# A change to a kernel

A Trainium2 kernel in raw Bass. Each change is traced through the code before it is run; then its result is given, and at the end why.

## The inputs

From the reference program:

~~~python
D_MODEL = 1024
BATCH = 1
SEQ = 512
DEPTH = 2
CHUNK = 64
RMS_EPS = 1e-6
S5_WIDTH = 512
S5_GROUP_CH = 16
S5_GROUPS = S5_WIDTH // S5_GROUP_CH
S5_STATE = 64
ML_HEADS = 4
ML_HEAD_DIM = 128
ML_WIDTH = ML_HEADS * ML_HEAD_DIM
ML_CONV = 4
AB_IN = S5_WIDTH + 3 * ML_WIDTH
AB_OUT = S5_WIDTH + ML_WIDTH
SWA_Q_HEADS = 16
SWA_KV_HEADS = 2
SWA_GROUP = SWA_Q_HEADS // SWA_KV_HEADS
SWA_HEAD_DIM = 64
SWA_WINDOW = 128
SWA_WIN_CHUNKS = SWA_WINDOW // CHUNK
SWA_QKV = (SWA_Q_HEADS + 2 * SWA_KV_HEADS) * SWA_HEAD_DIM
N_REL_BUCKETS = 32
REL_MAX_DIST = 128
D_FF = 2816
FFN_CONV = 3
N_EVEN = (DEPTH + 1) // 2
N_ODD = DEPTH // 2
kernel_name = 'hybrid_s5_mlstm_swa_convffn'
~~~

The reference program's inputs, by name, type and shape:

~~~text
x: float32 [1, 512, 1024]
rel_bias: float32 [32, 16]
norm_mix_g: float32 [2, 1024]
norm_ffn_g: float32 [2, 1024]
norm_final_g: float32 [1024]
ffn_w_up: float32 [2, 1024, 5632]
ffn_conv_w: float32 [2, 3, 2816]
ffn_conv_b: float32 [2, 2816]
ffn_w_down: float32 [2, 2816, 1024]
ab_w_in: float32 [1, 1024, 2048]
s5_log_dt: float32 [1, 32]
s5_a_re: float32 [1, 32, 64]
s5_a_im: float32 [1, 32, 64]
s5_b_re: float32 [1, 32, 64, 16]
s5_b_im: float32 [1, 32, 64, 16]
s5_c_re: float32 [1, 32, 16, 64]
s5_c_im: float32 [1, 32, 16, 64]
s5_d: float32 [1, 512]
s5_w_glu: float32 [1, 512, 512]
ml_conv_w: float32 [1, 4, 512]
ml_conv_b: float32 [1, 512]
ml_w_q: float32 [1, 4, 128, 128]
ml_w_k: float32 [1, 4, 128, 128]
ml_w_gates: float32 [1, 1536, 8]
ml_b_gates: float32 [1, 8]
ml_norm_g: float32 [1, 512]
ab_w_out: float32 [1, 1024, 1024]
swa_w_qkv: float32 [1, 1024, 1280]
swa_b_qkv: float32 [1, 1280]
swa_sinks: float32 [1, 16]
swa_w_o: float32 [1, 1024, 1024]
~~~

## The kernel

This version passes the check below. Parts that the changes do not touch are left out, as marked.

~~~python
from contextlib import ExitStack
import numpy as np
import concourse.bass as bass
from concourse import mybir
P = 128
SEQ = 512
DM = 1024
KB = DM // P
D_FF = 2816
FJ = D_FF // P
HEADS = 4
SB = SEQ // P
GROUPS, GCH, STATE = 32, 16, 64
PAIRS = GROUPS // 2
# ... lines 15 to 20 stand in the diff
EPS = 1e-6
DEN_SCALE = EPS * P / DM
NUM_BANK = (6, 0, 6, 0)
EXPM_LOG = 10
T_IN, T_QK = 0, 12
T_O = 13
# ... lines 27 to 37 left out
O_IN, O_O, O_GLU, O_OUT = 0, 12, 16, 20
O_UP = [28, 98]
O_DN = [O_UP[0] + 2 * FJ, O_UP[1] + 2 * FJ]
O_QKV = O_DN[0] + KB
O_WO = O_QKV + NQKV
assert O_WO + KB == O_UP[1]
RAWS, RING = 2, 4
IN_BANK = (0, 1, 2, 3, 4, 5, 6, 0, 1, 2, 3, 0, 1, 2, 3, 0)
# ... lines 46 to 67 left out
class Steps:
    def __init__(self, sem):
        self.sem, self.n, self.i, self.per = sem, 0, None, 0
    def up(self, ins):
        ins.then_inc(self.sem, 1)
        self.n += 1
# ... lines 74 to 80 left out
def build(nc, wstream, xT, params, bc, consts, band, outT, u_scratch):
# ... lines 82 to 84 left out
    def sem(name):
        return ctx.enter_context(nc.semaphore(name))
    top = [nc.sbuf_base + (-nc.sbuf_base) % 64]
    def at(name, shape, offset, dt=f32):
        return nc.alloc_sbuf_tensor_at(name, shape, dt, offset=offset)
# ... lines 90 to 102 left out
    ident, tri = con[:, 0, :], con[:, 1, :]
    ones = sb("ones", [P, P])
# ... lines 105 to 107 left out
    ssum_at = top[0]
# ... lines 109 to 111 left out
    def col(name, j=0, parts=P):
        o = COLS[name][0] + j
        return prm[0:parts, o:o + 1]
    def cols(name, parts=P):
        o, n = COLS[name]
        return prm[0:parts, o:o + n]
    base = top[0]
    end = nc.sbuf_usable_end
# ... lines 120 to 134 left out
    (ff, gg, qT, kT, uc, uperm, xchi, xclo, sigo, xs, ksb) = plan(
        ("ff", F4, f32), ("gg", F4, f32), ("qT", [P, HEADS, SEQ], f32), ("kT", [P, HEADS, SEQ], f32),
        ("uc", [P, GROUPS, NCH], f32), ("uperm", [P, 4, SEQ], f32),
        ("xchi", [P, 4, SEQ], f32r), ("xclo", [P, 4, SEQ], f32r), ("sigo", [P, 4, SEQ], f32),
        ("xs", [P, 2, PAIRS, NCH], f32), ("ksb", [P, GROUPS, GCH], f32))
    gg_at = base + size(F4)
    m1_at = base + 2 * size(F4)
    v_at = m1_at + 3 * 8192
    xc_at = v_at + 8192
# ... lines 144 to 147 left out
    xin = at("xin", [P, KB, SEQ], m1_at)
    m1re = at("m1re", F2, xc_at)
    m1im = at("m1im", F2, xc_at + 8192)
    ga = at("ga", [P, 4, SEQ], m1_at)
    ysb = at("ysb", [P, 2, CH, 8, GCH], m1_at + 8192)
    vT = at("vT", [P, HEADS, SEQ], v_at)
    hsq = at("hsq", [P, SEQ], v_at)
# ... lines 155 to 161 stand in the diff
    hb = at("hb", [P, 2, SEQ], xc_at + 8192 + 4096)
    cdiag = at("cdiag", [P, 2, PAIRS, 2, GCH], sigo_at + 4096)
    nmrow = at("nmrow", [HEADS, SEQ], ssum_at - 4096)
    emrow = at("emrow", [32 + HEADS, SEQ], ssum_at - 2048)
    g8 = at("g8", [104, SEQ], ssum_at)
    tail = sigo_at + 8192 + size([P, 2, PAIRS, NCH]) + 2048
# ... lines 168 to 183 stand in the diff
        ("aq", [P, 8, SEQ], f32), ("akd", [P, 2, WIN + SEQ], f32), ("avT", [P, WIN + SEQ], f32),
        ("vwin", [P, NC, P], f32), ("bandsb", [P, 8, P], f32), ("sbuf2", [P, 2, 4, KW], f32),
        ("pbuf", [P, 4, 4, KW], f32), ("ptb", [P, 2, SEQ], f32), ("ohi", [P, 8, SEQ], f32r),
        ("olo", [P, 8, SEQ], f32r), ("st", [P, 4, 3, 4], f32))
    assert base + 5 * 16384 + 4096 <= h_at
    outb = at("outb", [P, KB, SEQ], xn_at)
    bank = [ctx.enter_context(nc.psum_tensor(f"bank{b}", [P, SEQ], f32)) for b in range(8)]
# ... lines 191 to 195 left out
    out_freed = sem("out_freed")
    params_in, con_in, bc_in, band_in = sem("params_in"), sem("con_in"), sem("bc_in"), sem("band_in")
# ... lines 198 to 201 left out
    mean_done, rstd_done, rms_done = sem("mean_done"), sem("rstd_done"), sem("rms_done")
    xhi_done, xlo_done = sem("xhi_done"), sem("xlo_done")
    dve_step, act_step, pool_step = sem("dve_step"), sem("act_step"), sem("pool_step")
# ... lines 205 to 212 left out
    dt_done, g_built, lam_sq = sem("dt_done"), sem("g_built"), sem("lam_sq")
    k_ready, k_copied, k_final, toep_clear, toep_built = (sem(n) for n in (
        "k_ready", "k_copied", "k_final", "toep_clear", "toep_built"))
    m1_ready, m1_copied = sem("m1_ready"), sem("m1_copied")
    s5in_ready, s5in_copied, scan_done = sem("s5in_ready"), sem("s5in_copied"), sem("scan_done")
    qk_ready, gates_ready, gates_copied, fsel_ready = (sem(n) for n in (
# ... lines 219 to 223 left out
    nmb_ready, emb_ready, e_done, sc_ready, w_done, w_used = (sem(n) for n in (
        "nmb_ready", "emb_ready", "e_done", "sc_ready", "w_done", "w_used"))
# ... lines 226 to 231 left out
    x_back, cdiag_set = sem("x_back"), sem("cdiag_set")
    g0_done, g_mid, q_done, q_evac, k_evac, f_done = (sem(n) for n in (
# ... lines 234 to 240 stand in the diff
        "asc_ready", "asc_read", "asc_done", "aexp_done", "anorm_done", "apt_ready", "apt_copied", "ao_ready"))
    asum_inv = sem("asum_inv")
# ... lines 243 to 245 left out
    HALF = [slice(0, SEQ // 2), slice(SEQ // 2, SEQ)]
# ... lines 247 to 259 left out
    def _(sp):
        pairs_of = wstream[0:T_END - 1].rearrange("(r s) p f -> r s p f", s=RAWS)
        sp.dma_start(prm[:, 0:KB], params[:, 0:KB]).then_inc(gain_in, 16)
        for k in range(KB):
            sp.dma_start(xin[:, k, :], xT[:, k, :]).then_inc(x_in[k], 16)
            if k < 4:
                part = slice(512 * (k % 2), 512 * (k % 2) + 512)
                sp.dma_start(raw[:, k // 2, part], wstream[k // 2][:, part]).then_inc(
# ... lines 268 to 270 left out
        for t in (2, 3):
            for k in range(2):
                part = slice(512 * k, 512 * k + 512)
# ... lines 274 to 298 left out
        def gather(s):
            src = u_scratch.rearrange("m (g i) s c -> i (m g) s c", i=GCH)[:, :, CH - 1 - s, :]
# ... lines 301 to 329 left out
        for k in range(8):
            part, ms = HALF[k // 4], slice(2 * (k % 4), 2 * (k % 4) + 2)
# ... lines 332 to 335 left out
    def _(pool):
        steps = Steps(pool_step)
        G = nc.gpsimd
        def do(ins):
            steps.up(ins)
        def settle():
            pool.wait_ge(pool_step, steps.value())
# ... lines 343 to 362 left out
        W, M, PP, Tt, Uu, C = (sm[:, k:k + 4, :].rearrange("p (r k) j -> p r (k j)", r=2)
                               for k in (2, 6, 10, 14, 18, 22))
        pole, turning = slice(0, PAIRS), slice(PAIRS, 2 * PAIRS)
        def tt(o, a, b, op):
            do(G.tensor_tensor(o, a, b, op))
        def ts(o, a, s1, op0, s2=None, op1=ALU.bypass):
            if s2 is None:
                do(G.tensor_scalar(o, a, s1, None, op0))
            else:
                do(G.tensor_scalar(o, a, s1, s2, op0, op1))
        def both(ap):
            return ap.unsqueeze(1).to_broadcast([P, 2] + list(ap.shape)[1:])
        def product(a, b0, b1, t=Tt, u=Uu):
            tt(t, a, both(b0), ALU.mult)
            tt(u, a, both(b1), ALU.mult)
            settle()
# ... lines 379 to 384 left out
        G.tensor_tensor(den, Tt[:, 0, pole], Tt[:, 1, pole], ALU.add).then_inc(lam_sq, 1)
# ... lines 386 to 404 left out
        for k in range(EXPM_LOG + 1):
            tt(M[:, 0, :], Tt[:, 0, :], Uu[:, 1, :], ALU.subtract)
            tt(M[:, 1, :], Tt[:, 1, :], Uu[:, 0, :], ALU.add)
            settle()
            if k < EXPM_LOG:
                ts(C[:, 0, :], M[:, 0, :], 2.0, ALU.add)
                tt(Uu, M, both(M[:, 1, :]), ALU.mult)
# ... lines 412 to 419 stand in the diff
        tt(Cp[:, 1, :], Tp[:, 1, :], Up[:, 0, :], ALU.add)
        pool.wait_ge(s5_recip, 1)
        settle()
        tt(Pp, Cp, both(den), ALU.mult)
        settle()
        T5 = ptmp[:, 0:2, :].rearrange("p r (a b) -> p r a b", b=GCH)
        U5 = ptmp[:, 2:4, :].rearrange("p r (a b) -> p r a b", b=GCH)
        BB = bcp[:, 0:2, :].rearrange("p r (a b) -> p r a b", b=GCH)
        def wide(ap):
            return ap.unsqueeze(1).unsqueeze(3).to_broadcast([P, 2, PAIRS, GCH])
        def g_step(s, src, br, bi, last=None):
            tt(T5, src, wide(br), ALU.mult)
            tt(U5, src, wide(bi), ALU.mult)
            settle()
            tt(gg[:, 0, :, s * GCH:(s + 1) * GCH], T5[:, 0], U5[:, 1], ALU.subtract)
            ins = G.tensor_tensor(gg[:, 1, :, s * GCH:(s + 1) * GCH], T5[:, 1], U5[:, 0], ALU.add)
            steps.up(ins) if last is None else ins.then_inc(last, 1)
# ... lines 437 to 450 stand in the diff
            settle()
            tt(qq[:, 0, n:2 * n, :], Tq[:, 0, 0:n, :], Uq[:, 1, 0:n, :], ALU.subtract)
            ins = G.tensor_tensor(qq[:, 1, n:2 * n, :], Tq[:, 1, 0:n, :], Uq[:, 0, 0:n, :], ALU.add)
            ins.then_inc(q_done, 1) if n == 4 else steps.up(ins)
            if n < 4:
# ... lines 456 to 473 stand in the diff
        settle()
        ts(Uz[:, 0, :], Uz[:, 0, :], -0.5, ALU.mult, 1.5, ALU.add)
# ... lines 476 to 533 stand in the diff
        for w in range(2 * NC):
            p4 = pbuf[:, w % 4, :, 0:KW - 1]
            pool.wait_ge(asum_inv, w + 1)
            G.tensor_tensor(p4, p4, st[:, w % 4, 2, :].unsqueeze(2).to_broadcast([P, 4, P]),
# ... lines 538 to 542 left out
    def _(act):
        steps = Steps(act_step)
        A = nc.scalar.activation
        def split_hi(t, i=0, per=0):
            act.wait_ge(raw_in[t % RAWS], i * (8 * per) + 16 * (t // RAWS + 1))
            if t >= RING:
                wait_tile_used(act, (t - RING, i, per) if per else t - RING)
            A(whi[:, t % RING, :], raw[:, t % RAWS, :], ACT.Copy).then_inc(hi_done, 1)
        def square(src, n, slot, i=0, per=0):
            if n >= 2:
                act.wait_ge(acc_done, i * per + n - 1)
            A(sq[:, slot, :], src, ACT.Square).then_inc(sq_done, 1)
        def last_factor():
            act.wait_ge(out_freed, O_DN[1])
            for hf in range(2):
# ... lines 558 to 566 left out
                A(rstd[:, HALF[hf]], rstd[:, HALF[hf]], ACT.Exp, scale=-0.5).then_inc(half_factor, 1)
        def row_factor(n):
            act.preload_act_table_set("natural_log_exp_and_others")
            act.wait_ge(mean_done, n + 1)
# ... lines 571 to 574 left out
            A(rstd[:, :], rstd[:, :], ACT.Exp, scale=-0.5).then_inc(rstd_done, 1)
# ... lines 576 to 578 left out
        for k in range(KB):
            act.wait_ge(x_in[k], 16)
            A(xhi[:, k, :], xin[:, k, :], ACT.Copy, scale=col("g_mix0", k)).then_inc(xhi_done, 1)
            t, part = k // 2, slice(512 * (k % 2), 512 * (k % 2) + 512)
            act.wait_ge(raw_in[t % RAWS] if k % 2 else half_in[t], 16 * (t // RAWS + 1) if k % 2 else 16)
            A(whi[:, t, part], raw[:, t % RAWS, part], ACT.Copy).then_inc(hi_done if k % 2 else half_hi, 1)
            if k == 0:
                act.wait_ge(params_in, 16)
                A(sm[:, 39, :], cols("ldt"), ACT.Exp).then_inc(dt_done, 1)
        for m in range(KB):
# ... lines 589 to 594 stand in the diff
                m = t - 5
                act.wait_ge(mconv_done, m + 1)
# ... lines 597 to 600 left out
                A(xchi[:, m, :], xcf[:, :], ACT.Copy).then_inc(xchi_done, 1)
        act.wait_ge(c_negated, 1)
        act.wait_ge(pads_set, 1)
        for f in range(2):
            r = slice(STATE * f, STATE * f + STATE)
            A(cdiag[r, :, :, f, :], bcp[r, 2:4, :].rearrange("p r (j i) -> p r j i", i=GCH),
              ACT.Copy).then_inc(cdiag_set, 1)
        split_hi(T_QK + 2)
        for hd in range(HEADS):
            act.wait_ge(qk_ready, hd + 1)
            A(qT[:, hd, :], bank[QK_BANK[hd]][:, :], ACT.Copy).then_inc(q_evac, 1)
        split_hi(T_QK + 3)
        for hd in range(HEADS):
            act.wait_ge(qk_ready, HEADS + hd + 1)
            A(kT[:, hd, :], bank[QK_BANK[hd]][:, :], ACT.Copy).then_inc(k_evac, 1)
        split_hi(T_QK + RING)
        for b in range(8):
            act.wait_ge(m1_ready, b + 1)
            dst = (m1re if b < 4 else m1im)[:, 4 * (b % 4):4 * (b % 4) + 4, :]
            A(dst, bank[4 + b % 4][:, :].rearrange("p (j q) -> p j q", q=P), ACT.Copy).then_inc(m1_copied, 1)
        act.wait_ge(k_ready, 1)
        A(kt[:, :], bank[3][:, :], ACT.Copy).then_inc(kt_copied, 1)
        for r in range(2):
# ... lines 624 to 627 left out
            ins.then_inc(s5in_copied, 1)
        for hd in range(HEADS):
            act.wait_ge(vtok_ready, hd + 1)
            A(vtok[:, hd, :, :], bank[4 + hd][:, :].rearrange("p (s v) -> p s v", v=P),
              ACT.Copy).then_inc(vtok_copied, 1)
        act.preload_act_table_set("natural_log_exp_and_others")
        act.wait_ge(fsel_ready, 1)
        A(lf[:, :], bank[1][0:HEADS, :], ACT.Abs).then_inc(absf_done, 1)
        act.wait_ge(absf_done, 1)
# ... lines 637 to 647 stand in the diff
                act.wait_ge(w_done, SB * (hd - 1) + s + 1)
            A(ebuf[:, E_AT[s]:E_AT[s] + E_WIDTH[s]], bank[2][:, P * s:], ACT.Exp, bias=acol[:, s, hd:hd + 1]).then_inc(e_done, 1)
        def head_squares(hd):
            act.wait_ge(w_used, SB * (hd + 1))
# ... lines 652 to 656 left out
            A(dsq[:, hd % 2, :], bank[NUM_BANK[hd] + 1][:, :], ACT.Square, scale=DEN_SCALE ** 0.5).then_inc(dsq_done, 1)
        def head_factor(hd):
            act.wait_ge(hms_added, hd + 1)
            steps.up(A(dsq[:, hd % 2, :], dsq[:, hd % 2, :], ACT.Ln, scale=float(DM // P)))
            act.wait_ge(act_step, steps.value())
            A(dsq[:, hd % 2, :], dsq[:, hd % 2, :], ACT.Exp, scale=-0.5).then_inc(hfac_done, 1)
        def head_hi(hd):
            act.wait_ge(o_scaled, hd + 1)
            A(xhi[:, 4 + hd, :], hb[:, hd % 2, :], ACT.Copy).then_inc(ybhi_done, 1)
        def s5_output(q):
            act.wait_ge(y_ready, q + 1)
            A(ysb[:, q // 2, :, 4 * (q % 2):4 * (q % 2) + 4, :].rearrange("p t j i -> p j t i"),
              bank[6 + q % 2][:, :].rearrange("p (j t i) -> p j t i", t=CH, i=GCH), ACT.Copy).then_inc(y_copied, 1)
        def s5_gelu(half):
            for k in range(2):
                act.wait_ge(yt_ready, 2 * half + k + 1)
                A(ga[:, 2 * half:2 * half + 2, 256 * k:256 * k + 256].rearrange("p f (t c) -> p t f c", c=NCH),
                  bank[2 + k][:, :].rearrange("p (t f c) -> p t f c", f=2, c=NCH),
                  ACT.Gelu_apprx_tanh).then_inc(gelu_done, 1)
            act.wait_ge(gelu_done, 2 * half + 2)
            for m in (2 * half, 2 * half + 1):
                A(xhi[:, m, :], ga[:, m, :], ACT.Copy).then_inc(gahi_done, 1)
# ... lines 679 to 685 stand in the diff
        act.preload_act_table_set("natural_log_exp_and_others")
        for hd in range(HEADS):
# ... lines 688 to 694 left out
            if hd + 1 < HEADS:
                decay(hd + 1, 2)
# ... lines 697 to 702 stand in the diff
        s5_output(1)
        head_factor(HEADS - 1)
# ... lines 705 to 713 left out
        def gated_hi(m):
            act.wait_ge(out_freed, O_GLU + m + 1)
            A(xhi[:, m, :], yaf[:, m, :], ACT.Copy).then_inc(yahi_done, 1)
# ... lines 717 to 725 left out
        def residual_squares(splits, o0, n, g):
            for m in range(KB):
                if m < KB - 1 and splits[m]:
                    split_hi(splits[m])
                if m == KB - 1 and n == 1:
                    for b in range(KB - 1):
                        act.wait_ge(x_free, b + 1)
                        A(xhi[:, b, :], h[:, b, :], ACT.Copy, scale=col(g, b)).then_inc(xhi_done, 1)
                act.wait_ge(out_freed, o0 + m + 1)
                if m == KB - 1 or n == 3:
                    A(xhi[:, m, :], h[:, m, :], ACT.Copy, scale=col(g, m)).then_inc(xhi_done, 1)
                square(h[:, m, :], KB * n + m, m % 2)
            split_hi(splits[-1])
        def mlp(l):
# ... lines 740 to 750 left out
            def down(i, last):
                for s in range(12):
                    if not (last and s >= 8):
                        split_hi(d0 + s + RING, i, 12)
                    if s % 3 == 2 and not (last and s == 11):
# ... lines 756 to 758 left out
                        if l == 0:
                            o = COLS["g_mix1"][0] + m
                            A(xhi[:, i * 4 + m, :], h[:, i * 4 + m, :], ACT.Copy,
                              scale=prm[:, bass.ds(i * 4 + o, 1)]).then_inc(xhi_done, 1)
# ... lines 763 to 809 left out
    def _(dve):
        steps = Steps(dve_step)
        V = nc.vector
        def settle():
            dve.wait_ge(dve_step, steps.value())
        def split_lo(t, i=0, per=0):
            dve.wait_ge(hi_done, i * per + (t + 1))
            V.tensor_tensor(wlo[:, t % RING, :], raw[:, t % RAWS, :], whi[:, t % RING, :].bitcast(f32),
                            ALU.subtract).then_inc(lo_done, 1)
# ... lines 819 to 824 left out
        for k in range(KB):
            dve.wait_ge(x_in[k], 16)
            dve.wait_ge(xhi_done, k + 1)
            V.scalar_tensor_tensor(out=xlo[:, k, :], in0=xin[:, k, :], scalar=col("g_mix0", k),
                                   in1=xhi[:, k, :].bitcast(f32), op0=ALU.mult,
                                   op1=ALU.subtract).then_inc(xlo_done, 1)
            t, part = k // 2, slice(512 * (k % 2), 512 * (k % 2) + 512)
            dve.wait_ge(hi_done if k % 2 else half_hi, t + 1)
            V.tensor_tensor(wlo[:, t, part], raw[:, t % RAWS, part], whi[:, t, part].bitcast(f32),
                            ALU.subtract).then_inc(lo_done if k % 2 else half_lo, 1)
# ... lines 835 to 845 left out
        V.reciprocal(sm[:, 26, :], sm[:, 26, :]).then_inc(s5_recip, 1)
# ... lines 847 to 849 left out
        def wide(ap):
            return ap.unsqueeze(1).unsqueeze(3).to_broadcast([P, 2, PAIRS, GCH])
        t5, u5 = gtmp, bank[5][:, :].rearrange("p (r j i) -> p r j i", r=2, i=GCH)
        qp = bank[4][:, 0:2 * SUP * PAIRS].rearrange("p (r k j) -> p r k j", r=2, j=PAIRS)
        def g_step(s):
            steps.up(V.tensor_tensor(t5[:, :, :, :], gg[:, :, :, 0:GCH], wide(qp[:, 0, s - 1, :]), ALU.mult))
            steps.up(V.tensor_tensor(u5, gg[:, :, :, 0:GCH], wide(qp[:, 1, s - 1, :]), ALU.mult))
            settle()
            part = slice(s * GCH, (s + 1) * GCH)
            steps.up(V.tensor_tensor(gg[:, 0, :, part], t5[:, 0], u5[:, 1], ALU.subtract))
            V.tensor_tensor(gg[:, 1, :, part], t5[:, 1], u5[:, 0], ALU.add).then_inc(g_mid, 1)
            settle()
# ... lines 862 to 881 stand in the diff
            wait_tile_used(dve, T_O + m)
            V.tensor_tensor(sigo[:, m, :], bank[IN_BANK[O_O + m]][:, :], rstd[:, :], ALU.mult).then_inc(out_freed, 1)
        def conv_lo(m):
            dve.wait_ge(xchi_done, m + 1)
            V.tensor_tensor(xclo[:, m, :], xcf[:, :], xchi[:, m, :].bitcast(f32),
                            ALU.subtract).then_inc(xclo_done, 1)
        for t in range(12):
# ... lines 889 to 892 left out
            src = bank[IN_BANK[t]]
            m = t % 4
            if t < 4:
                V.tensor_tensor(uperm[:, m, :].rearrange("p (s c) -> p c s", s=CH),
                                src[:, :].rearrange("p (c s) -> p c s", s=CH),
                                rstd[:, :].rearrange("p (c s) -> p c s", s=CH), ALU.mult).then_inc(out_freed, 1)
            elif t < 8:
                if m:
                    dve.wait_ge(mconv_done, m)
                V.tensor_tensor(xpad[:, 3:], src[:, :], rstd[:, :], ALU.mult).then_inc(out_freed, 1)
# ... lines 903 to 917 left out
            else:
                if m == 0:
                    dve.wait_ge(u_saved, 16)
                if m == 3:
                    split_lo(T_QK + 1)
                    split_lo(T_QK + 2)
                    wait_tile_used(dve, t)
                V.tensor_tensor(vT[:, m, :], src[:, :], rstd[:, :], ALU.mult).then_inc(out_freed, 1)
            if t == 8:
                conv_lo(3)
# ... lines 928 to 950 stand in the diff
        dve.wait_ge(fsel_ready, 2)
        steps.up(V.tensor_tensor(arow[:, :], bank[0][0:HEADS, :], fcum[:, :], ALU.subtract))
        settle()
        steps.up(V.tensor_tensor_scan(lf[:, :], arow[:, :], arow[:, :], 0.0, ALU.max, ALU.max))
        settle()
# ... lines 956 to 978 stand in the diff
            dve.wait_ge(e_done, k + 1)
            diag = ebuf[:, E_AT[s]:E_AT[s] + P]
            steps.up(V.scalar_tensor_tensor(out=diag, in0=diag, scalar=1.0, in1=tri, op0=ALU.min, op1=ALU.mult))
# ... lines 982 to 1004 left out
            V.tensor_tensor(hb[:, hd % 2, :], hb[:, hd % 2, :], dsq[:, hd % 2, :], ALU.mult).then_inc(o_scaled, 1)
        def head_lo(hd):
# ... lines 1007 to 1017 stand in the diff
                weights(SB * hd + 1)
# ... lines 1019 to 1026 stand in the diff
            if hd + 1 < HEADS:
                weights(SB * (hd + 1))
            if hd:
                head_sum(hd - 1)
        head_gate(HEADS - 1)
        head_scale(HEADS - 2)
# ... lines 1033 to 1036 left out
        for m in range(4):
            dve.wait_ge(gahi_done, m + 1)
            V.tensor_tensor(xlo[:, m, :], ga[:, m, :], xhi[:, m, :].bitcast(f32),
                            ALU.subtract).then_inc(galo_done, 1)
        def gated_lo(m):
            dve.wait_ge(yahi_done, m + 1)
            V.tensor_tensor(xlo[:, m, :], yaf[:, m, :], xhi[:, m, :].bitcast(f32),
                            ALU.subtract).then_inc(ya_done, 1)
        def gated(m):
            dve.wait_ge(glusig_done, m + 1)
            V.tensor_tensor(yaf[:, m, :].rearrange("p (c s) -> p c s", s=CH),
                            ga[:, m, :].rearrange("p (s c) -> p c s", s=CH),
                            gsig[:, m, :].rearrange("p (s c) -> p c s", s=CH), ALU.mult).then_inc(out_freed, 1)
# ... lines 1050 to 1146 left out
        def qkv_tile(m):
            wait_tile_used(dve, T_QKV + m)
            src = bank[(O_QKV + m) % 4]
# ... lines 1150 to 1163 left out
            dst = avT[:, WIN:] if m == 1 else aq[:, m - 2, :]
# ... lines 1165 to 1167 left out
        def scores(w):
            pair, part = w // 2, w % 2
# ... lines 1170 to 1189 left out
        def item_lo(v):
            part = slice(256 * (v % 2), 256 * (v % 2) + 256)
# ... lines 1192 to 1230 left out
    def _(pe):
# ... lines 1232 to 1237 left out
        def product(t, o, i=0, per=0, fresh=None, frees=False):
            pe.wait_ge(lo_done, i * per + (t + 1))
            if o >= 4:
                pe.wait_ge(out_freed, i * per + (o - 3))
            for b in range(KB):
                if fresh is not None:
                    pe.wait_ge(fresh[0], fresh[1] + b + 1)
                ins = block3(bank[o % 4][:, :], t % RING, b, xhi[:, b, :], xlo[:, b, :], b == 0, b == KB - 1)
                if frees and b < KB - 1:
                    ins.then_inc(x_free, 1)
            ins.then_inc(tile_used, 1)
# ... lines 1249 to 1254 left out
        for _ in range(12):
# ... lines 1256 to 1265 left out
        def project(t, o):
            pe.wait_ge(lo_done, t + 1)
            need = max([k + 1 for k in range(o) if IN_BANK[k] == IN_BANK[o]] + [0])
            if need:
                pe.wait_ge(out_freed, need)
            for b in range(KB):
                ins = block3(bank[IN_BANK[o]][:, :], t % RING, b, xhi[:, b, :], xlo[:, b, :],
                             b == 0, b == KB - 1)
            ins.then_inc(tile_used, 1)
# ... lines 1275 to 1286 left out
        pe.wait_ge(k_evac, 1)
        project(T_O, O_O)
        def s5_in_turned(b):
# ... lines 1290 to 1292 left out
                ins = transpose(bank[4 + b % 4][:, k * P:(k + 1) * P],
                                (gre if b < 4 else gim)[:, 4 * (b % 4) + k, :], P)
# ... lines 1295 to 1302 stand in the diff
        for k in range(12):
            q = k % 4
            ins = MM(bank[0][32 * q:32 * q + 8, :], cols("wg")[:, 8 * k:8 * k + 8],
                     (qT, kT, vT)[k % 3][:, k // 3, :], start=k < 4, stop=k >= 8)
        ins.then_inc(gates_ready, 1)
# ... lines 1308 to 1317 left out
        ins.then_inc(k_ready, 1)
        pe.wait_ge(m1_copied, 8)
        pe.wait_ge(u_back, 16 * CH)
# ... lines 1321 to 1326 left out
        for hd in range(HEADS):
            pe.wait_ge(s5in_copied, 1 + hd // 2)
            for s in range(SB):
                ins = transpose(bank[4 + hd][:, s * P:(s + 1) * P], vT[:, hd, s * P:(s + 1) * P], P)
# ... lines 1331 to 1345 stand in the diff
            ins = transpose(bank[4][:, s * HEADS:(s + 1) * HEADS], arow[:, s * P:(s + 1) * P], HEADS)
        ins.then_inc(acol_ready, 1)
        def broadcast_max(hd):
            if hd:
                pe.wait_ge(e_done, SB * hd)
            MM(bank[2][:, :], ident[0:HEADS, hd:hd + 1].to_broadcast([HEADS, P]), nmrow[:, :],
# ... lines 1352 to 1382 left out
        def s5_transposes(half):
            pe.wait_ge(y_copied, 2 * half + 2)
            for k in range(2):
                if half:
                    pe.wait_ge(gelu_done, k + 1)
                for t in range(4 * k, 4 * k + 4):
                    src = ysb[:, half, t, :, :].rearrange("p j i -> p (j i)")
                    ins = transpose(bank[2 + k][:, (t % 4) * P:(t % 4 + 1) * P], src, P)
                ins.then_inc(yt_ready, 1)
        pe.wait_ge(out_freed, O_O + 2)
# ... lines 1393 to 1397 left out
        pe.wait_ge(k_copied, 1)
        pe.wait_ge(emrow_done, 1)
        for hd in range(HEADS):
            for s in range(SB):
# ... lines 1402 to 1410 left out
                MM(bank[NUM_BANK[hd] + 1][:, P * s:], ones[:, :], w, start=s == 0, stop=s == SB - 1).then_inc(w_used, 1)
# ... lines 1412 to 1417 left out
                if s == 2 and hd:
                    mean_square(hd - 1)
# ... lines 1420 to 1427 stand in the diff
        s5_output(1)
        mean_square(HEADS - 1)
# ... lines 1430 to 1533 left out
        def item_scores(w):
            pair, part = w // 2, w % 2
# ... lines 1536 to 1555 left out
        def item_out(v):
            pair, part = v // 2, v % 2
# ... lines 1558 to 1620 left out
def kernel(**inputs):
# ... lines 1622 to 1638 left out
    def mlp(l):
        up = _tiles(a["ffn_w_up"][l])
# ... lines 1641 to 1643 left out
        for w in _tiles(a["ffn_w_down"][l]):
            for k0, k1 in ((0, 8), (8, 15), (15, FJ)):
                part = w[:, k0 * P:k1 * P]
# ... lines 1647 to 1699 left out
    u_scratch = nc.dram_tensor("u_scratch", (4, P, CH, NCH), dt, kind="Internal").ap()
# ... lines 1701 to 1704 left out
~~~

## The check

Each version is built for the chip and then run in the instruction-level simulator with its race detector on. The run must end, and the outputs must be finite and agree with the reference within bounds. A version can fail by a data race, a semaphore race, a deadlock, NaN or inf, wrong values, a read of memory that it has not written, or a refusal by the build. The simulator fills memory that was never written with NaN and refuses most reads of bytes that still belong to an earlier tile.

## Change 1, to the kernel above

~~~diff
--- before.py
+++ after.py
@@ -15,6 +15,7 @@
 CH = P // GCH
 NCH = SEQ // CH
 SUP = 8
+HALF_CH = NCH // 2
 QH, AHD, WIN = 16, 64, 64
 NC = SEQ // WIN
 KW = 2 * WIN + 1
@@ -155,7 +156,7 @@
     dsq = at("dsq", [P, 2, SEQ], v_at + 2048)
     vtok = at("vtok", [P, HEADS, SB, P], xc_at)
     yaf = at("yaf", [P, 4, SEQ], xc_at)
-    kt = at("kt", [P, SEQ], gg_at + 12288)
+    lf = at("lf", [HEADS, SEQ], xc_at + 8192)
     arow = at("arow", [HEADS, SEQ], xc_at + 8192 + 4096)
     fcum = at("fcum", [HEADS, SEQ], xc_at + 8192 + 6144)
     wbuf = at("wbuf", [P, 2, SEQ], xc_at + 8192)
@@ -168,16 +169,16 @@
     bcp, xpad, cacc, xcf, ptmp, sm, qq, acol, turn = plan(
         ("bcp", [P, 4, PAIRS * GCH], f32), ("xpad", [P, 3 + SEQ], f32), ("cacc", [P, SEQ], f32),
         ("xcf", [P, SEQ], f32), ("ptmp", [P, 4, 256], f32), ("sm", [P, 40, PAIRS], f32),
-        ("qq", [P, 2, SUP, PAIRS], f32), ("acol", [P, SB, HEADS], f32),
-        ("turn", [P, 2, PAIRS, NCH], f32), start=tail)
+        ("qq", [P, 2, SUP, 2 * PAIRS], f32), ("acol", [P, SB, HEADS], f32),
+        ("turn", [P, 2, PAIRS, HALF_CH], f32), start=tail)
     pt_at = tail + 4096 + 2112 + 2 * 2048
     ebuf = at("ebuf", [P, sum(E_WIDTH)], tail + 4096)
-    tprod = at("tprod", [P, 2, PAIRS // 2, NCH], gg_at)
-    uprod = at("uprod", [P, 2, PAIRS // 2, NCH], gg_at + 4096)
-    skipb = at("skipb", [GCH, SEQ], gg_at + 14336)
-    radius = at("radius", [P, PAIRS, NCH], gg_at + 8192)
+    tprod = at("tprod", [P, 2, PAIRS, HALF_CH], gg_at)
+    uprod = at("uprod", [P, 2, PAIRS, HALF_CH], gg_at + 4096)
+    xr = at("xr", [P, 2, 2, PAIRS, HALF_CH], gg_at + 8192)
+    kt = at("kt", [P, SEQ], tail + 4096)
+    skipb = at("skipb", [GCH, SEQ], ssum_at - 2048)
     rtmp = at("rtmp", [P, 2, 2, PAIRS, GCH], tail + 4096 + 2112)
-    lf = at("lf", [HEADS, SEQ], tail + 4096)
     fre, fim = ff[:, 0, :, :], ff[:, 1, :, :]
     gre, gim = gg[:, 0, :, :], gg[:, 1, :, :]
     (aq, akd, avT, vwin, bandsb, sbuf2, pbuf, ptb, ohi, olo, st) = plan(
@@ -234,7 +235,9 @@
         "g0_done", "g_mid", "q_done", "q_evac", "k_evac", "f_done"))
     kt_copied, kt_ready = sem("kt_copied"), sem("kt_ready")
     c_negated, f_last = sem("c_negated"), sem("f_last")
-    radius_set, turned, turned_scan = sem("radius_set"), sem("turned"), sem("turned_scan")
+    radius_done, radius_set, min_done = sem("radius_done"), sem("radius_set"), sem("min_done")
+    turned, turned_scan, carry_done, skip_set = (sem(n) for n in (
+        "turned", "turned_scan", "carry_done", "skip_set"))
     kdup_in = sem("kdup_in")
     qkv_done, vwin_ready, vwin_copied = sem("qkv_done"), sem("vwin_ready"), sem("vwin_copied")
     asc_ready, asc_read, asc_done, aexp_done, anorm_done, apt_ready, apt_copied, ao_ready = (sem(n) for n in (
@@ -412,8 +415,8 @@
                 settle()
                 tt(Tt, M, both(C[:, 0, :]), ALU.mult)
                 settle()
-        ts(qq[:, 0, 0, :], M[:, 0, pole], 1.0, ALU.add)
-        ts(qq[:, 1, 0, :], M[:, 1, pole], 1.0, ALU.mult)
+        ts(qq[:, 0, 0, :], M[:, 0, :], 1.0, ALU.add)
+        ts(qq[:, 1, 0, :], M[:, 1, :], 1.0, ALU.mult)
         Tp, Up, Cp, Pp = (x[:, :, pole] for x in (Tt, Uu, C, PP))
         product(M[:, :, pole], lr, ni, Tp, Up)
         tt(Cp[:, 0, :], Tp[:, 0, :], Up[:, 1, :], ALU.subtract)
@@ -437,14 +440,12 @@
             if last is None:
                 settle()
         pool.wait_ge(bc_in, 16)
-        neg = bcp[:, 3, :]
-        G.tensor_scalar(neg, neg, -1.0, None, ALU.mult).then_inc(c_negated, 1)
         g_step(0, BB, Pp[:, 0, :], Pp[:, 1, :], g0_done)
-        Tq, Uq = (ptmp[:, k:k + 2, 0:4 * PAIRS].rearrange("p r (a b) -> p r a b", b=PAIRS) for k in (0, 2))
+        Tq, Uq = (ptmp[:, k:k + 2, 0:8 * PAIRS].rearrange("p r (a b) -> p r a b", b=2 * PAIRS) for k in (0, 2))
         pool.wait_ge(g0_done, 1)
         settle()
         for n in (1, 2, 4):
-            q_re, q_im = (qq[:, r, n - 1, :].unsqueeze(1).unsqueeze(1).to_broadcast([P, 2, n, PAIRS])
+            q_re, q_im = (qq[:, r, n - 1, :].unsqueeze(1).unsqueeze(1).to_broadcast([P, 2, n, 2 * PAIRS])
                           for r in range(2))
             tt(Tq[:, :, 0:n, :], qq[:, :, 0:n, :], q_re, ALU.mult)
             tt(Uq[:, :, 0:n, :], qq[:, :, 0:n, :], q_im, ALU.mult)
@@ -456,18 +457,11 @@
                 settle()
         pool.wait_ge(q_done, 1)
         settle()
-        for s in range(4, CH):
-            g_step(s, gg[:, :, :, 0:GCH], qq[:, 0, s - 1, :], qq[:, 1, s - 1, :], g_built)
-            pool.wait_ge(g_built, s - 3)
-            settle()
-        Z, Tz, Uz = M[:, :, turning], Tt[:, :, turning], Uu[:, :, turning]
-        ts(Z[:, 0, :], Z[:, 0, :], 1.0, ALU.add)
-        settle()
-        for _ in range(3):
-            product(Z, Z[:, 0, :], Z[:, 1, :], Tz, Uz)
-            tt(Z[:, 0, :], Tz[:, 0, :], Uz[:, 1, :], ALU.subtract)
-            tt(Z[:, 1, :], Tz[:, 1, :], Uz[:, 0, :], ALU.add)
-            settle()
+        for s in range(5, CH):
+            g_step(s, gg[:, :, :, 0:GCH], qq[:, 0, s - 1, pole], qq[:, 1, s - 1, pole], g_built)
+            pool.wait_ge(g_built, s - 4)
+            settle()
+        Z, Tz, Uz, radii = qq[:, :, CH - 1, turning], Tt[:, :, turning], Uu[:, :, turning], C[:, 0, turning]
         tt(Tz, Z, Z, ALU.mult)
         settle()
         tt(Uz[:, 0, :], Tz[:, 0, :], Tz[:, 1, :], ALU.add)
@@ -476,58 +470,65 @@
         settle()
         tt(turn[:, :, :, 0], Z, both(Uz[:, 0, :]), ALU.mult)
         settle()
-        tt(Tz, turn[:, :, :, 0], qq[:, :, CH - 1, :], ALU.mult)
-        settle()
-        tt(C[:, 0, turning], Tz[:, 0, :], Tz[:, 1, :], ALU.add)
+        tt(Tz, turn[:, :, :, 0], qq[:, :, CH - 1, pole], ALU.mult)
+        settle()
+        G.tensor_tensor(radii, Tz[:, 0, :], Tz[:, 1, :], ALU.add).then_inc(radius_done, 1)
         n = 1
-        while n < NCH:
-            m = min(n, GCH)
-            Tn, Un = (ptmp[:, k:k + 2, 0:m * PAIRS].rearrange("p r (a b) -> p r a b", b=m) for k in (0, 2))
-            t_re, t_im = (turn[:, r:r + 1, :, n - 1:n].to_broadcast([P, 2, PAIRS, m]) for r in range(2))
-            for o in range(0, n, m):
-                tt(Tn, turn[:, :, :, o:o + m], t_re, ALU.mult)
-                tt(Un, turn[:, :, :, o:o + m], t_im, ALU.mult)
-                settle()
-                tt(turn[:, 0, :, n + o:n + o + m], Tn[:, 0], Un[:, 1], ALU.subtract)
-                tt(turn[:, 1, :, n + o:n + o + m], Tn[:, 1], Un[:, 0], ALU.add)
-                settle()
+        while n < HALF_CH:
+            Tn, Un = (ptmp[:, k:k + 2, 0:n * PAIRS].rearrange("p r (a b) -> p r a b", b=n) for k in (0, 2))
+            t_re, t_im = (turn[:, r:r + 1, :, n - 1:n].to_broadcast([P, 2, PAIRS, n]) for r in range(2))
+            tt(Tn, turn[:, :, :, 0:n], t_re, ALU.mult)
+            tt(Un, turn[:, :, :, 0:n], t_im, ALU.mult)
+            settle()
+            tt(turn[:, 0, :, n:2 * n], Tn[:, 0], Un[:, 1], ALU.subtract)
+            tt(turn[:, 1, :, n:2 * n], Tn[:, 1], Un[:, 0], ALU.add)
+            settle()
             n *= 2
+        jump = PP[:, :, turning]
+        pool.wait_ge(radius_done, 1)
+        tt(jump, turn[:, :, :, HALF_CH - 1], both(radii), ALU.mult)
+        CC = bcp[:, 2:4, :].rearrange("p r (a b) -> p r a b", b=GCH)
+        pool.wait_ge(c_negated, 1)
+        pool.wait_ge(mean_done, 1)
+        pool.wait_ge(g_mid, 4)
+        for s in (6, 7):
+            tt(T5, CC, wide(qq[:, 0, s, pole]), ALU.mult)
+            tt(U5, CC, wide(qq[:, 1, s, pole]), ALU.mult)
+            settle()
+            slot = slice(s * GCH, (s + 1) * GCH)
+            tt(ff[:, 0, :, slot], T5[:, 0], U5[:, 1], ALU.add)
+            G.tensor_tensor(ff[:, 1, :, slot], T5[:, 1], U5[:, 0], ALU.subtract).then_inc(f_last, 1)
+            pool.wait_ge(f_last, s - 5)
+            settle()
+        G.tensor_tensor(skipb[:, :].rearrange("p (g i) -> p g i", i=GCH),
+                        ident[0:GCH, 0:GCH].unsqueeze(1).to_broadcast([GCH, GROUPS, GCH]),
+                        cols("ddiag", GCH).unsqueeze(2).to_broadcast([GCH, GROUPS, GCH]),
+                        ALU.mult).then_inc(skip_set, 1)
+        def turned_by(dst, src, back):
+            tt(tprod[:, :, :, :], src, turn[:, 0:1, :, :].to_broadcast([P, 2, PAIRS, HALF_CH]), ALU.mult)
+            tt(uprod[:, :, :, :], src, turn[:, 1:2, :, :].to_broadcast([P, 2, PAIRS, HALF_CH]), ALU.mult)
+            settle()
+            tt(dst[:, 0], tprod[:, 0], uprod[:, 1], ALU.add if back else ALU.subtract)
+            return G.tensor_tensor(dst[:, 1], tprod[:, 1], uprod[:, 0], ALU.subtract if back else ALU.add)
+        part = [xs[:, :, :, HALF_CH * b:HALF_CH * (b + 1)] for b in range(2)]
         pool.wait_ge(k_ready, 1)
-        ts(radius[:, :, :], C[:, 0, turning].unsqueeze(2).to_broadcast([P, PAIRS, NCH]), 1.0, ALU.mult)
-        settle()
-        G.memset(radius[:, :, 0:1], 0.0).then_inc(radius_set, 1)
-        def turned_by(hf, back):
-            js = slice(PAIRS // 2 * hf, PAIRS // 2 * (hf + 1))
-            x = xs[:, :, js, :]
-            tt(tprod[:, :, :, :], x, turn[:, 0:1, js, :].to_broadcast([P, 2, PAIRS // 2, NCH]), ALU.mult)
-            tt(uprod[:, :, :, :], x, turn[:, 1:2, js, :].to_broadcast([P, 2, PAIRS // 2, NCH]), ALU.mult)
-            settle()
-            tt(x[:, 0], tprod[:, 0], uprod[:, 1], ALU.add if back else ALU.subtract)
-            ins = G.tensor_tensor(x[:, 1], tprod[:, 1], uprod[:, 0], ALU.subtract if back else ALU.add)
-            return ins
         pool.wait_ge(s5in_copied, 2)
-        for hf in range(2):
-            turned_by(hf, True).then_inc(turned, 1)
-            pool.wait_ge(turned, hf + 1)
-            settle()
-        CC = bcp[:, 2:4, :].rearrange("p r (a b) -> p r a b", b=GCH)
-        tt(T5, CC, wide(qq[:, 0, CH - 1, :]), ALU.mult)
-        tt(U5, CC, wide(qq[:, 1, CH - 1, :]), ALU.mult)
-        pool.wait_ge(mean_done, 1)
-        pool.wait_ge(c_negated, 1)
-        pool.wait_ge(g_mid, 3)
-        settle()
-        last = slice((CH - 1) * GCH, CH * GCH)
-        tt(ff[:, 0, :, last], T5[:, 0], U5[:, 1], ALU.add)
-        G.tensor_tensor(ff[:, 1, :, last], T5[:, 1], U5[:, 0], ALU.subtract).then_inc(f_last, 1)
-        pool.wait_ge(f_last, 1)
-        settle()
-        for hf in range(2):
-            pool.wait_ge(turned_scan, 2 * hf + 2)
-            turned_by(hf, False).then_inc(scan_done, 1)
-            pool.wait_ge(scan_done, hf + 1)
-            settle()
-        pool.wait_ge(k_final, 1)
+        for b in range(2):
+            turned_by(xr[:, b], part[b], True).then_inc(turned, 1)
+            pool.wait_ge(turned, b + 1)
+            settle()
+        end, head = xr[:, 0, :, :, HALF_CH - 1], xr[:, 1, :, :, 0]
+        pool.wait_ge(turned_scan, 2)
+        product(end, jump[:, 0, :], jump[:, 1, :], Tz, Uz)
+        tt(Tz[:, 0, :], Tz[:, 0, :], Uz[:, 1, :], ALU.subtract)
+        tt(Tz[:, 1, :], Tz[:, 1, :], Uz[:, 0, :], ALU.add)
+        settle()
+        G.tensor_tensor(head, head, Tz, ALU.add).then_inc(carry_done, 1)
+        for b in range(2):
+            pool.wait_ge(turned_scan, 2 * b + 2)
+            turned_by(part[b], xr[:, b], False).then_inc(scan_done, 1)
+            pool.wait_ge(scan_done, b + 1)
+            settle()
         G.memset(toep[:, :, :, :], 0.0).then_inc(toep_clear, 1)
         sum_squares(1)
         sum_squares(2)
@@ -589,6 +590,8 @@
             square(xin[:, m, :], m, m % 2)
         split_hi(RING)
         row_factor(0)
+        act.wait_ge(bc_in, 16)
+        A(bcp[:, 3, :], bcp[:, 3, :], ACT.Copy, scale=-1.0).then_inc(c_negated, 1)
         for t in range(1, 10):
             split_hi(t + RING)
             if 5 <= t < 9:
@@ -637,11 +640,16 @@
         A(lf[:, :], lf[:, :], ACT.Exp, scale=-1.0).then_inc(expf_done, 1)
         act.wait_ge(expf_done, 1)
         A(lf[:, :], lf[:, :], ACT.Ln, bias=1.0).then_inc(lnf_done, 1)
+        act.wait_ge(min_done, 1)
+        act.wait_ge(radius_done, 1)
+        radius = bank[1][:, :].rearrange("p (j c) -> p j c", c=HALF_CH)
+        A(radius[:, :, 0:1], ones[:, 0:1].unsqueeze(2).to_broadcast([P, PAIRS, 1]), ACT.Copy, scale=0.0)
+        A(radius[:, :, 1:], sm[:, 23, :].unsqueeze(2).to_broadcast([P, PAIRS, HALF_CH - 1]),
+          ACT.Copy).then_inc(radius_set, 1)
         split_hi(T_O + RING)
         split_hi(T_O + 1 + RING)
         act.wait_ge(sum_rows, 1)
         A(emrow[32:32 + HEADS, :], fcum[:, :], ACT.Exp, scale=-2.0).then_inc(emrow_done, 1)
-        split_hi(T_O + 2 + RING)
         def decay(hd, s):
             act.wait_ge(nmb_ready, hd + 1)
             if hd:
@@ -679,7 +687,6 @@
         act.wait_ge(acol_copied, 1)
         for s in range(SB):
             decay(0, s)
-        split_hi(T_O + 3 + RING)
         for m in range(4):
             act.wait_ge(out_freed, O_O + m + 1)
             A(sigo[:, m, :], sigo[:, m, :], ACT.Sigmoid).then_inc(sigo_done, 1)
@@ -697,6 +704,8 @@
                 decay(hd + 1, 3)
             if hd:
                 head_factor(hd - 1)
+            if 1 <= hd < 3:
+                split_hi(T_O + 1 + hd + RING)
         head_squares(HEADS - 1)
         head_hi(HEADS - 2)
         s5_output(0)
@@ -862,20 +871,23 @@
             dve.wait_ge(g_mid, s)
         c2 = bcp[:, 2:4, :].rearrange("p r (j i) -> p r j i", i=GCH)
         def turned_half(n):
-            hf, r = n // 2, n % 2
-            js = slice(PAIRS // 2 * hf, PAIRS // 2 * (hf + 1))
+            b, r = n // 2, n % 2
             dve.wait_ge(radius_set, 1)
-            dve.wait_ge(turned, hf + 1)
-            x = xs[:, r, js, :].rearrange("p j c -> p (j c)")
-            V.tensor_tensor_scan(x, radius[:, js, :].rearrange("p j c -> p (j c)"), x, 0.0,
-                                 ALU.mult, ALU.add).then_inc(turned_scan, 1)
-        def read_out(s):
-            steps.up(V.tensor_tensor(rtmp[:, 0], c2, wide(qq[:, 0, s, :]), ALU.mult))
-            steps.up(V.tensor_tensor(rtmp[:, 1], c2, wide(qq[:, 1, s, :]), ALU.mult))
+            dve.wait_ge(turned, b + 1)
+            if b:
+                dve.wait_ge(carry_done, 1)
+            x = xr[:, b, r, :, :].rearrange("p j c -> p (j c)")
+            V.tensor_tensor_scan(x, bank[1][:, :], x, 0.0, ALU.mult, ALU.add).then_inc(turned_scan, 1)
+        qr = bank[2][:, 0:2 * SUP * PAIRS].rearrange("p (r k j) -> p r k j", r=2, j=PAIRS)
+        qs = qq[:, :, :, 0:PAIRS]
+        ur = bank[1][:, :].rearrange("p (r j i) -> p r j i", r=2, i=GCH)
+        def read_out(s, q, u):
+            steps.up(V.tensor_tensor(rtmp[:, 0], c2, wide(q[:, 0, s, :]), ALU.mult))
+            steps.up(V.tensor_tensor(u, c2, wide(q[:, 1, s, :]), ALU.mult))
             settle()
             part = slice(s * GCH, (s + 1) * GCH)
-            steps.up(V.tensor_tensor(ff[:, 0, :, part], rtmp[:, 0, 0], rtmp[:, 1, 1], ALU.add))
-            V.tensor_tensor(ff[:, 1, :, part], rtmp[:, 0, 1], rtmp[:, 1, 0], ALU.subtract).then_inc(f_done, 1)
+            steps.up(V.tensor_tensor(ff[:, 0, :, part], rtmp[:, 0, 0], u[:, 1], ALU.add))
+            V.tensor_tensor(ff[:, 1, :, part], rtmp[:, 0, 1], u[:, 0], ALU.subtract).then_inc(f_done, 1)
             settle()
             dve.wait_ge(f_done, s + 1)
         def out_gate(m):
@@ -928,23 +940,31 @@
         dve.wait_ge(g0_done, 1)
         dve.wait_ge(q_done, 1)
         dve.wait_ge(out_freed, 7)
-        steps.up(V.tensor_copy(qp, qq[:, :, :, :]))
-        settle()
-        for step in range(1, 4):
+        steps.up(V.tensor_copy(qp, qq[:, :, :, 0:PAIRS]))
+        settle()
+        for step in range(1, 5):
             g_step(step)
+        out_gate(0)
+        dve.wait_ge(c_negated, 1)
+        dve.wait_ge(k_evac, 2)
+        dve.wait_ge(out_freed, O_O + 1)
+        steps.up(V.tensor_copy(qr, qq[:, :, :, 0:PAIRS]))
+        settle()
+        read_out(0, qr, ur)
+        read_out(1, qr, ur)
+        dve.wait_ge(gates_ready, 1)
+        V.tensor_scalar(g8[:, :], bank[0][0:104, :], col("bgate", 0, 104), None, ALU.add).then_inc(gates_copied, 1)
+        for step in range(2, 5):
+            read_out(step, qr, ur)
         split_lo(T_QK + 3)
         split_lo(T_QK + RING)
-        out_gate(0)
-        read_out(0)
-        read_out(1)
-        dve.wait_ge(gates_ready, 1)
-        V.tensor_scalar(g8[:, :], bank[0][0:104, :], col("bgate", 0, 104), None, ALU.add).then_inc(gates_copied, 1)
-        for step in range(2, CH - 1):
-            read_out(step)
+        read_out(5, qs, rtmp[:, 1])
+        dve.wait_ge(kt_ready, 1)
+        V.tensor_copy(ksb[:, :, :], bank[6][:, :].rearrange("p (g i) -> p g i", i=GCH)).then_inc(k_copied, 1)
         dve.wait_ge(lnf_done, 1)
-        steps.up(V.scalar_tensor_tensor(out=lf[:, :], in0=bank[1][0:HEADS, :], scalar=0.0, in1=lf[:, :],
-                                        op0=ALU.min, op1=ALU.subtract))
-        settle()
+        V.scalar_tensor_tensor(out=lf[:, :], in0=bank[1][0:HEADS, :], scalar=0.0, in1=lf[:, :],
+                               op0=ALU.min, op1=ALU.subtract).then_inc(min_done, 1)
+        dve.wait_ge(min_done, 1)
         steps.up(V.tensor_tensor_scan(fcum[:, :], ones[0:HEADS, 0:1].to_broadcast([HEADS, SEQ]), lf[:, :], 0.0,
                                       ALU.mult, ALU.add))
         settle()
@@ -956,23 +976,15 @@
         V.tensor_scalar(nmrow[:, :], lf[:, :], -1.0, None, ALU.mult).then_inc(rows_done, 1)
         V.tensor_tensor(fcum[:, :], lf[:, :], fcum[:, :], ALU.add).then_inc(sum_rows, 1)
         out_gate(1)
-        dve.wait_ge(k_ready, 1)
-        skip = skipb[:, :].rearrange("p (g i) -> p g i", i=GCH)
-        steps.up(V.tensor_tensor(skip, ident[0:GCH, 0:GCH].unsqueeze(1).to_broadcast([GCH, GROUPS, GCH]),
-                                 cols("ddiag", GCH).unsqueeze(2).to_broadcast([GCH, GROUPS, GCH]), ALU.mult))
-        split_lo(T_O + RING)
         turned_half(0)
         turned_half(1)
-        split_lo(T_O + 1 + RING)
-        dve.wait_ge(kt_ready, 1)
-        V.tensor_copy(ksb[:, :, :], bank[6][:, :].rearrange("p (g i) -> p g i", i=GCH)).then_inc(k_copied, 1)
         dve.wait_ge(acol_ready, 1)
         V.tensor_copy(acol[:, :, :], bank[4][:, 0:SB * HEADS].rearrange("p (s h) -> p s h", h=HEADS)
                       ).then_inc(acol_copied, 1)
         dve.wait_ge(k_copied, 1)
-        settle()
-        V.tensor_tensor(ksb[0:GCH, :, :], ksb[0:GCH, :, :], skip, ALU.add).then_inc(k_final, 1)
-        dve.wait_ge(k_final, 1)
+        dve.wait_ge(skip_set, 1)
+        V.tensor_tensor(ksb[0:GCH, :, :], ksb[0:GCH, :, :], skipb[:, :].rearrange("p (g i) -> p g i", i=GCH),
+                        ALU.add).then_inc(k_final, 1)
         out_gate(2)
         def weights(k):
             hd, s = k // SB, k % SB
@@ -1007,11 +1019,11 @@
             dve.wait_ge(ybhi_done, hd + 1)
             V.tensor_tensor(xlo[:, 4 + hd, :], hb[:, hd % 2, :], xhi[:, 4 + hd, :].bitcast(f32),
                             ALU.subtract).then_inc(yb_done, 1)
-        split_lo(T_O + 2 + RING)
         weights(0)
         turned_half(2)
         weights(1)
         turned_half(3)
+        split_lo(T_O + RING)
         out_gate(3)
         for hd in range(HEADS):
             if hd:
@@ -1019,8 +1031,9 @@
                 head_gate(hd - 1)
             weights(SB * hd + 2)
             if hd == 0:
-                split_lo(T_O + 3 + RING)
+                split_lo(T_O + 1 + RING)
             if hd >= 2:
+                split_lo(T_O + hd + RING)
                 head_scale(hd - 2)
                 head_lo(hd - 2)
             weights(SB * hd + 3)
@@ -1295,8 +1308,8 @@
             ins.then_inc(m1_ready, 1)
         pe.wait_ge(con_in, 16)
         pe.wait_ge(out_freed, 7)
-        pe.wait_ge(g_built, CH - 4)
-        pe.wait_ge(g_mid, 3)
+        pe.wait_ge(g_built, CH - 5)
+        pe.wait_ge(g_mid, 4)
         for b in range(4):
             s5_in_turned(b)
         pe.wait_ge(k_evac, HEADS)
@@ -1331,15 +1344,16 @@
             ins.then_inc(vtok_ready, 1)
         pe.wait_ge(out_freed, O_O + 1)
         pe.wait_ge(gates_copied, 1)
+        pe.wait_ge(f_done, 5)
         for half in (1, 0):
             MM(bank[half][0:HEADS, :], cols("selg", 104)[:, 4 * half:4 * half + HEADS], g8[:, :],
                start=True, stop=True).then_inc(fsel_ready, 1)
-        project(T_O + 1, O_O + 1)
         pe.wait_ge(kt_copied, 1)
         pe.wait_ge(vtok_copied, HEADS)
         for jb in range(4):
             ins = transpose(bank[6][:, jb * P:(jb + 1) * P], kt[:, jb * P:(jb + 1) * P], P)
         ins.then_inc(kt_ready, 1)
+        project(T_O + 1, O_O + 1)
         project(T_O + 2, O_O + 2)
         pe.wait_ge(rows_done, 1)
         for s in range(SB):
@@ -1420,8 +1434,8 @@
         broadcast_floor(HEADS - 1)
         pe.wait_ge(toep_built, 16 * CH)
         pe.wait_ge(scan_done, 2)
-        pe.wait_ge(f_done, CH - 1)
-        pe.wait_ge(f_last, 1)
+        pe.wait_ge(f_done, CH - 2)
+        pe.wait_ge(f_last, 2)
         pe.wait_ge(num_gated, HEADS - 1)
         pe.wait_ge(dsq_done, HEADS - 1)
         s5_output(0)
~~~

### Trace

1. The hunks in order.
 - `HALF_CH` = 32 (NCH = 512/8 = 64).
 - Aliases: `lf` to xc_at+8192, `kt` to tail+4096, `skipb` to ssum_at-2048. `xr` is new at gg_at+8192; `tprod`/`uprod` are reshaped, `qq` widened, `turn` halved.
 - Semaphores `radius_done`, `min_done`, `carry_done`, `skip_set`.
 - Pool: powers of both pole halves, g_step from s=5, no negation, `radii`, a shorter `turn`, ff slots 6 and 7, skip, the scan in two time halves with a carry, no `k_final` wait.
 - ACT: negates C, fills the radius in bank 1, moves `split_hi` calls.
 - DVE: one more g_step, `qr` in bank 2, `ur` in bank 1, reordered read_outs and splits, scans reading bank 1.
 - PE: wait counts, `f_done` 5, kt transposes ahead of project(T_O+1).

2. Powers. `qq` is [P,2,8,32]; n=1,2,4 fill rows 1, 2..3, 4..7. Tq is 8*16 = 128 columns = 4 x 32, enough for n=4. Row 7 holds the eighth power of both halves, which is what three squarings of 1+M gave. Only `0:PAIRS` is copied to `qp` and `qr`. Closed.

3. Chunk scan. The second half reuses turn[0..31], so its first step needs radius*turn[31]*z_31 added. `jump` is turn[31]*radii, `end` is xr[:,0,:,:,31], and the complex product is Tz0-Uz1, Tz1+Uz0, added to `head`. Radius column 0 is zero, so each j restarts from its own head. Pool waits `turned_scan` 2 before reading `end`; DVE waits `carry_done` before halves 2 and 3. Values are right.

4. Radius. C[:,0,turning] is sm row 23, which ACT reads after `radius_done`. Bank 1 is 16*32 = 512 columns. ACT writes fp32, legal in PSUM. The first fill has no increment, but the second's `radius_set` follows it on ACT, whose queue the Trainium skill (PSUM page) calls strict FIFO. ACT writes after `min_done`, the last printed reader of fsel in bank 1. Head 1's denominator also goes to bank 1 (NUM_BANK[1]+1). Does PE overwrite it early? It needs weights(4), issued on DVE after `turned_half(3)`. Closed for printed users.

5. `qr`, `ur`. IN_BANK[12]=1 and IN_BANK[13]=2. DVE waits `out_freed` 13 before using bank 1 and `k_evac` 2 before bank 2 (QK_BANK is left out; PE's wait of `k_evac` 1 before its bank 1 project fits the order 1, 2). PE waits `f_done` 5 before fsel writes bank 1 and before project(T_O+1) writes bank 2. Each tensor_tensor has one PSUM input: `c2` with `qr`, then `rtmp` with `u`. Step 5 uses SBUF. Closed.

6. Counts. g_mid 1..4, g_built for s=5,6,7 = 3 = CH-5. f_done 0..5 = 6 = CH-2; f_last reaches 2. PE waits match.

7. Aliases. tprod 4096 + uprod 4096 + xr 8192 = 16384 bytes, exactly gg, entered after `k_ready`, which follows PE's reads of gg. `lf` overlies m1im and wbuf slot 0. Its first write is behind fsel, after PE's input products; wbuf's first write follows e_done, behind `rows_done` and `sum_rows` by way of acol and emrow. `kt` overlies xpad and ebuf; ebuf waits `acol_copied`, after PE read kt. `skipb` uses partitions 0..15 and the printed emrow write uses 32..35. qq grows 1024 bytes, turn shrinks 4096.

8. The dropped `k_final` wait. Could toep be cleared and its DMAs start before ksb is final? Pool reaches the memset only after `turned_scan` 4; DVE issues `turned_half(3)` after the `k_final` add on its FIFO. Closed even if SP waits only on `toep_clear`.

9. Stream order. T_O=13. DVE now does lo(15), lo(16) after read_out(4). PE before `f_done` 5 needs only lo(13). ACT's hi(17) and hi(18) need raw slots freed by lo(15) and lo(16), and tiles 13 and 14 used; both come before any e_done. hi(19) at hd=1 needs lo(17), issued before the head loop. hi(20) at hd=2 needs lo(18), at DVE hd=0. DVE's lo(19) at hd=2 needs hi(19), which waits on hms_added 1 from DVE's hd=1. No cycle, provided SP refills slot by slot; those lines are left out.

10. C negation. ACT waits `bc_in`, then increments `c_negated`. Pool CC, DVE read_out and cdiag all wait on it. The place where SP issues the bc load is left out.

11. ff slots 6 and 7. Pool waits `mean_done`, `c_negated`, `g_mid` 4 and settles between T5/U5 and their use; `f_last` is awaited at 1, then 2. Closed on the printed lines.

12. Skip on Pool. It reads `ident[0:GCH, 0:GCH]`, that is `con`, loaded by a DMA signalled by `con_in`. Who orders that load before this read? The old instruction ran on DVE after `dve.wait_ge(k_ready, 1)`, and PE passes `pe.wait_ge(con_in, 16)` before it raises `k_ready`. Now the instruction stands ahead of `pool.wait_ge(k_ready, 1)`.
 The printed waits before it, besides those in `settle`, are `s5_recip`, `bc_in`, g0_done, q_done, g_built, `radius_done`, `c_negated`, `mean_done`, `g_mid` 4 and `f_last`. `c_negated` comes from ACT behind `bc_in` and the row factor. `g_mid` 4 comes from DVE behind q_done and `out_freed` 7, which rest on projections that PE issues before its `con_in` wait. `mean_done` is needed by row_factor(0), earlier still. None carries `con_in`.

13. Could another completion stand in for it? The Trainium skill (DMA page) says DMAs through the same engine are not ordered and that only the full semaphore says the data landed; whether `bc_in` covers `con` is left open here. Pool's opening lines (343-362, 386-404) are left out; no printed Pool work before the change read `con`, so nothing printed calls for a wait there. The ddiag columns come from prm, whose `params_in` wait would stand in the omitted Pool lines.

14. Weighing. The arithmetic, bank reuse, carry and ring order hold on the printed lines. What stays open is Pool's read of `ident` against the consts DMA: the move from behind `k_ready` removes the printed ordering. It would be met as an unordered DMA write and Pool read, whatever the real timing. It closes if an omitted line already makes Pool wait on `con_in`, directly or through another engine. The forecast is a data race, with moderate confidence.

Verdict before the run: it fails with a data race (chance of passing: 46 in 100).

### Result

The version passed the check.

## Why change 1 passed

A near version failed with a data race:

~~~text
RaceCondition: Single-core race (core 0)
WRITE(rtmp_118) without proper synchronization with prior op WRITE(ebuf_112) which is Activation instruction #94, but this WRITE is only synchronized with Activation instructions through #88.
Prior Instruction I-939 : ACT Activation wait:S[w_done]>=2 out=[dt.float32@ebuf_112_set+512:[[1280, 128], [1, 384]]] in=[dt.float32@bank2_set+128:[[512, 128], [1, 384]], dt.float32@acol_110_set+5:[[16, 128], [1, 1]], 1, 0] func=ActivationFunctionType.Exp  update:S[e_done]++1
[cut]
~~~

From that version to this one:

~~~diff
--- before.py
+++ after.py
@@ -490,14 +490,15 @@
         CC = bcp[:, 2:4, :].rearrange("p r (a b) -> p r a b", b=GCH)
         pool.wait_ge(c_negated, 1)
-        tt(T5, CC, wide(qq[:, 0, CH - 1, pole]), ALU.mult)
-        tt(U5, CC, wide(qq[:, 1, CH - 1, pole]), ALU.mult)
         pool.wait_ge(mean_done, 1)
         pool.wait_ge(g_mid, 4)
-        settle()
-        last = slice((CH - 1) * GCH, CH * GCH)
-        tt(ff[:, 0, :, last], T5[:, 0], U5[:, 1], ALU.add)
-        G.tensor_tensor(ff[:, 1, :, last], T5[:, 1], U5[:, 0], ALU.subtract).then_inc(f_last, 1)
-        pool.wait_ge(f_last, 1)
-        settle()
+        for s in (6, 7):
+            tt(T5, CC, wide(qq[:, 0, s, pole]), ALU.mult)
+            tt(U5, CC, wide(qq[:, 1, s, pole]), ALU.mult)
+            settle()
+            slot = slice(s * GCH, (s + 1) * GCH)
+            tt(ff[:, 0, :, slot], T5[:, 0], U5[:, 1], ALU.add)
+            G.tensor_tensor(ff[:, 1, :, slot], T5[:, 1], U5[:, 0], ALU.subtract).then_inc(f_last, 1)
+            pool.wait_ge(f_last, s - 5)
+            settle()
         G.tensor_tensor(skipb[:, :].rearrange("p (g i) -> p g i", i=GCH),
                         ident[0:GCH, 0:GCH].unsqueeze(1).to_broadcast([GCH, GROUPS, GCH]),
@@ -1037,6 +1038,4 @@
                 head_lo(hd - 2)
             weights(SB * hd + 3)
-            if hd == 0:
-                read_out(6, qs, rtmp[:, 1])
             if hd + 1 < HEADS:
                 weights(SB * (hd + 1))
@@ -1436,6 +1435,6 @@
         pe.wait_ge(toep_built, 16 * CH)
         pe.wait_ge(scan_done, 2)
-        pe.wait_ge(f_done, CH - 1)
-        pe.wait_ge(f_last, 1)
+        pe.wait_ge(f_done, CH - 2)
+        pe.wait_ge(f_last, 2)
         pe.wait_ge(num_gated, HEADS - 1)
         pe.wait_ge(dsq_done, HEADS - 1)
~~~

The riskiest place is where the read-outs for slots 6 and 7 of `ff` are computed. DVE's `read_out` writes `rtmp`, at `tail + 4096 + 2112`, which is 528 floats into `ebuf` (`tail + 4096`).

In the near version `read_out(6, qs, rtmp[:, 1])` ran at `hd == 0`, after `weights(SB * hd + 3)`. DVE had then waited only for `e_done` 4. ACT had already been allowed on by `w_done` 2 to write head 1's s=1 block, floats 512 to 895 (`ebuf_112_set+512`, 384 wide). The message names that pair: DVE's `rtmp` write is ordered with ACT only through #88, not with #94. `rtmp` starts at 528, so the two overlap.

Here slots 6 and 7 are computed on Pool in `T5`/`U5`, which are `ptmp`. That starts at `pt_at` = tail+10304, beyond `ebuf`'s end at tail+9216 (1280 floats, the row width in the message). DVE's last use of `rtmp` is `read_out(5, qs, rtmp[:, 1])`. It closes with `dve.wait_ge(f_done, s + 1)` before `acol_copied`, which ACT awaits before `decay(0, s)`. PE's `f_done` `CH - 2` = 6 and `f_last` 2 match.

The rule comes from the message: overlapping writes on two engines need a wait between them.

On a chip. No chip run of this version is shown, and a pass in the simulator leaves that open.

The trace in hindsight. Step 14 went wrong, and the last sentence of step 12, "None carries `con_in`", says more than the printed lines support. Step 12 showed only that no printed wait puts `con_in` before Pool's read of `ident[0:GCH, 0:GCH]`. Step 14 then turned the lack of a printed wait into the forecast, though step 13 had noted that Pool's opening lines are left out. The pass shows that the checker found the read ordered, likely by an omitted line; the printed code cannot name it, and the evidence supported only an open question.

Step 7 listed the aliases but skipped `rtmp` against `ebuf`, the pair that decides the neighbouring version. Step 11 closed slots 6 and 7 on waits alone and never asked where the scratch lies. The printed offsets, `pt_at` and the place of `read_out(5, ...)` before `acol_copied` would have shown why moving slot 6 to Pool's `ptmp` is safe. The counts in steps 2, 6 and 9 hold on recount.

To carry over. When a computation moves to another point or engine, compare the byte range of its scratch with whatever aliases it is live at that point. A wait that is merely not printed, with lines of that engine left out, is an open question and not a race.
